# A change to a kernel

A Trainium2 kernel in raw Bass. Each change is traced through the code before it is run; then its result is given, and at the end why.

## The inputs

From the reference program:

~~~python
D_MODEL = 1024
BATCH = 1
SEQ = 512
DEPTH = 2
N_A = DEPTH // 2
N_B = DEPTH - N_A
N_VRES = max(N_A - 1, 0)
HEAD_DIM = 64
N_HEADS = D_MODEL // HEAD_DIM
D_FF = 4 * D_MODEL
DECAY_LORA = 64
AAA_LORA = 64
MV_LORA = 32
GATE_LORA = 160
Q_BLOCK = 128
N_MOD = 6
NORM_EPS = 1e-6
GN_EPS = 64e-5
L2_EPS = 1e-12
DEPTH_2 = 1
DN_HEADS = 8
DN_HEAD_DIM = 128
DN_WIDTH = DN_HEADS * DN_HEAD_DIM
CONV_K = 5
CHUNK = 64
MLA_HEADS = 8
Q_LORA = 512
KV_LORA = 256
NOPE_DIM = 128
ROPE_DIM = 64
V_DIM = 128
QK_DIM = NOPE_DIM + ROPE_DIM
MLA_WIDTH = MLA_HEADS * V_DIM
ROPE_THETA = 10000.0
N_EXPERTS = 16
CAPACITY_FACTOR = 2
D_EXPERT = 1024
N_BRANCHES = 2
EPS = 1e-6
IN_SPLITS = (3 * DN_WIDTH,
             DN_WIDTH,
             2 * DN_HEADS,
             2 * DN_HEADS,
             Q_LORA,
             KV_LORA,
             ROPE_DIM,
             N_BRANCHES * D_MODEL)
N_IN = sum(IN_SPLITS)
_drawn_inputs = setup_inputs
def setup_inputs(seed=0):
    out = dict(first_inputs(seed))
    for name, value in second_inputs(seed + 1).items():
        if name != "x":
            out[name + "_2"] = value
    return out
def setup_inputs(seed=0):
    import zlib
    import numpy as np
    out = dict(_drawn_inputs(seed))
    spreads = {}
    factors = {'rw_w1': 8.0,
     'rw_w2': 8.0,
     'rw_kk': 5.01,
     'rw_ka': 4.448,
     'rw_lnw': 4.926,
     'rw_lnb': 8.0,
     'kv_norm_g': 8.0,
     'kv_mod_b': 8.0,
     'kv_kg': 8.0,
     'fx_qg': 8.0,
     'final_g': 2.766,
     'b_mod_2': 3.941,
     'g_mix_2': 5.59,
     'a_log_2': 2.767,
     'dn_o_gain_2': 7.481,
     'q_gain_2': 8.0,
     'w_uq_2': 4.487,
     'kv_gain_2': 8.0,
     'g_ffn_2': 4.936}
    for name, (base, spread) in spreads.items():
        noise = np.random.default_rng([zlib.crc32(name.encode()), seed]).standard_normal(out[name].shape)
        drawn = base * np.exp(spread * noise) if base else spread * noise
        out[name] = __import__('jax').numpy.asarray(drawn.astype(out[name].dtype))
    for name, factor in factors.items():
        out[name] = (out[name] * factor).astype(out[name].dtype)
    return out
~~~

## The kernel

This version passes the check below. Parts that the changes do not touch are left out, as marked.

~~~python
import numpy as np
from contextlib import ExitStack
import concourse.bass as bass
from concourse import mybir
F32 = mybir.dt.float32
I32 = mybir.dt.int32
ALU = mybir.AluOpType
ACT = mybir.ActivationFunctionType
AX = mybir.AxisListType.X
P = 128
T = 512
D = 1024
KT = 8
EXPM05 = float(np.exp(-0.5))
MUL, ADD, SUB = ALU.mult, ALU.add, ALU.subtract
COPY, SQUARE, EXP, LN = ACT.Copy, ACT.Square, ACT.Exp, ACT.Ln
class Count:
    def __init__(self):
        self.n, self.at, self.known = 0, {}, False
# ... lines 20 to 24 left out
    def mark(self, *key):
        assert self.known or key not in self.at, key
        assert not self.known or self.at[key] == self.n, key
        self.at[key] = self.n
# ... lines 29 to 33 left out
        key = key if isinstance(key, tuple) else (key,)
# ... lines 35 to 40 left out
class Engine:
    def __init__(self, e):
        self.e, self.passed = e, {}
    def wait_ge(self, sem, value):
        if value > self.passed.get(id(sem), 0):
            self.passed[id(sem)] = value
            self.e.wait_ge(sem, value)
    def tt(self, o, x, y, op):
        return self.e.tensor_tensor(o, x, y, op)
    def ts(self, o, x, s1, s2, op0, op1):
        return self.e.tensor_scalar(o, x, s1, s2, op0, op1) if op1 is not None else self.e.tensor_scalar(o, x, s1, None, op0)
    def stt(self, o, x, s, y, op0, op1, **kw):
        return self.e.scalar_tensor_tensor(out=o, in0=x, scalar=s, in1=y, op0=op0, op1=op1, **kw)
    def mm(self, o, l, r, start, stop):
        return self.e.matmul(o, l, r, start=start, stop=stop, skip_group_check=True)
    def tr(self, o, i, ident):
        return self.e.transpose(o, i, ident)
    def act(self, o, i, func, scale=1.0, bias=0.0, accum=None):
        if accum is not None:
            return self.e.activation(o, i, func, bias=bias, scale=scale, accum_out=accum)
        return self.e.activation(o, i, func, bias=bias, scale=scale)
# ... lines 62 to 86 left out
def idle(n):
    for _ in range(n):
        yield
# ... lines 90 to 102 left out
def consts():
# ... lines 104 to 118 left out
    half = np.zeros((128, 1024))
# ... lines 120 to 123 left out
    lev64 = []
# ... lines 125 to 129 left out
    both = lambda lower, upper: np.where(up, upper, lower)
    out["d_incl"] = (i // 64 == j // 64) & both(j <= i, j >= i)
    f[:, 66], f[:, 67] = np.arange(128) < 64, np.arange(128) >= 64
    for n in range(2):
        f[:, 68 + n] = np.arange(128) % 4 == np.arange(128) % 64 // 32 * 2 + n
    for n in range(2):
        f[:, 68 + n] = np.arange(128) % 4 == np.arange(128) % 64 // 32 * 2 + n
    out["d_tri"] = np.concatenate([both(jj <= ii, jj >= ii), -1.0 * both(jj < ii, jj > ii)], axis=1)
    out["perm"] = np.concatenate([perm[:, 0:64], np.where(both(jj <= ii, jj >= ii), 0.0, -1e30)], axis=1)
# ... lines 139 to 146 stand in the diff
        out[f"r_lev{n}"] = np.concatenate(lev64[n:n + 2], axis=1)
    names = list(out)
    arr = np.concatenate([out[n].astype(np.float32) for n in names], axis=1)
    return {n: k for k, n in enumerate(names)}, arr, half[:16].astype(np.float32)
CON, _CARR, _PAIR = consts()
class Ring:
    def __init__(self, sems, first):
        self.sems, self.at, self.first = sems, {}, first
# ... lines 155 to 161 left out
        before, self.held[k] = self.held[k], key
        self.count[k] += 16 * parts
        self.at[key] = (k, self.count[k])
# ... lines 165 to 169 left out
def program(nc, a, out):
    ctx = ExitStack()
    with ctx:
        def sb(name, cols, dt=F32):
            return ctx.enter_context(nc.sbuf_tensor(name, [P, cols], dt))
        def new_sem(name):
            return ctx.enter_context(nc.semaphore(name))
        s_pe, s_dv, s_ac, s_gp = new_sem("pe_done"), new_sem("dve_done"), new_sem("act_done"), new_sem("pool_done")
        npe, ndv, nac, ngp = Count(), Count(), Count(), Count()
        s_in, s_x, s_park, s_pos, s_gate, s_gain, s_out = [new_sem(n) for n in ("s_in", "s_x", "s_park", "s_pos", "s_gate", "s_gain", "s_out")]
# ... lines 180 to 186 stand in the diff
        NCON = CON["r_mask"] * 128
# ... lines 188 to 190 left out
        ARENA = 29248
        A = sb("A", ARENA)
# ... lines 193 to 198 left out
        x3, h3 = kt(X[:, :]), kt(H[:, :])
# ... lines 200 to 203 left out
        def parity(n, rows=slice(0, P)):
            return C("iota")[rows, 68 + n:69 + n]
        def spread16(e, st, x, rows=slice(0, P)):
# ... lines 207 to 220 left out
        def parity(n, rows=slice(0, P)):
# ... lines 222 to 229 left out
        def C(name, n=128):
            k = CON[name] * 128
            return con[:, k:k + n]
# ... lines 233 to 242 left out
        def wv(k, off, rows, shape):
            n = int(np.prod(shape))
            assert off + n <= 2048
            v = W[rows[0]:rows[1], k * 2048 + off:k * 2048 + off + n] if k < NS else more[k - NS][rows[0]:rows[1], off:off + n]
            return v.rearrange("p (a b) -> p a b", a=shape[0]) if len(shape) == 2 else v
# ... lines 248 to 329 left out
        def pe_mod(pe, key, n, bc, after, late=0):
# ... lines 331 to 343 left out
        def ac_mod(ac, key, o, n, bc, late=0):
# ... lines 345 to 421 left out
        def ac_squares(ac, key, n, gain=None):
# ... lines 423 to 445 left out
        def ac_rstd(ac, key, b, eps=EPS):
# ... lines 447 to 493 left out
        def dv_norm(dv, key, g, sc):
            dv_gain(dv, gs, g, sc)
            dv.wait_ge(s_ac, nac["rstd", key])
            for k in range(KT):
                dv.tt(h3[:, k, :], x3[:, k, :], rstd, MUL).then_inc(s_dv, ndv("nx", key, k))
        def sp_proj(sp, key, w, nk, n, width=256):
            for n0 in range(0, n, width):
                wd = min(width, n - n0)
# ... lines 502 to 508 stand in the diff
                lk = ("pj", key, n0)
                k, there = ring[lk]
                pe.wait_ge(ring.sems[k], there)
                v = wv(k, 0, (0, P), (nk, wd))
                for c in range(0, wd, 128):
                    cw = min(128, wd - c)
                    b = banks[j % len(banks)]
                    if j >= len(banks):
                        pe.wait_ge(*emptied(j - len(banks)))
# ... lines 518 to 524 stand in the diff
                        npe.mark_next("free", *lk)
                    m.then_inc(s_pe, npe("pj", key, j))
                    j += 1
                    yield
        def dv_residual(dv, key, gate, n=KT):
# ... lines 530 to 532 left out
        cv = Carve()
# ... lines 534 to 560 left out
        def dv_mix(dv):
# ... lines 562 to 569 left out
            for i, (src, dst, j, c) in enumerate(((0, 0, 1, slice(0, 64)), (0, 0, 4, slice(64, 128)), (1, 1, 5, slice(0, 128)), (2, 2, 5, slice(0, 32)))):
                n = c.stop - c.start
                mu = col("rw_mu", 8 * j, 8).unsqueeze(2).broadcast_to([P, 8, n])
# ... lines 573 to 635 left out
        cv = Carve(3 * 4096 + 512 + 1024)
# ... lines 637 to 653 left out
        half = [slice(0, 64), slice(64, 128)]
        DECAY = EXPM05
        def rcon(name, off=0, n=64, rows=slice(0, P)):
            k = CON[name] * 128 - NCON + off
            return W[rows, 2048 * NS - 1024 + k:2048 * NS - 1024 + k + n]
        def over8(name, off):
            return rcon(name, off).unsqueeze(1).broadcast_to([P, 8, 64])
        def await_masks(e):
            k2, there = ring["lw2",]
# ... lines 663 to 668 stand in the diff
            return (ct + j) % 2
# ... lines 670 to 820 left out
                dv.e.tensor_tensor_scan(Lb[:, s], C("ones", 64), Lw[:, s], 0.0, MUL, ADD).then_inc(s_dv, ndv())
# ... lines 822 to 879 left out
            def each(b, l_, r_):
                for c in range(8):
                    for h in half:
                        m = pe.mm(bank8(b)[h, c, :], l_[h, c, :], r_[h, c, :], True, True)
                return m
# ... lines 885 to 1013 left out
                dv.e.tensor_copy(TT, bank8(x)).then_inc(s_dv, ndv("tt", ct, lev))
# ... lines 1015 to 1240 left out
            def both():
                for j in range(16):
                    load(sp, ("mw", l, j), *[(1024 * n, (0, P), (8, 128), rows128(up[:, 2048 * n + 128 * j:2048 * n + 128 * j + 128])) for n in range(2)])
                    yield
                    yield
                for n in range(4):
                    for c in range(4):
                        load(sp, ("mw", l, 16 + 4 * n + c), *[
                            (1024 * m + 512 * k, (0, P), (4, 128),
                             rows128(down[2048 * k + 512 * c:2048 * k + 512 * c + 512, 512 * m + 128 * n:512 * m + 128 * n + 128]))
                            for m in range(2) for k in range(2)])
                        yield
                        yield
# ... lines 1254 to 1284 left out
            def both():
                rhs = {1: h3[:, 0:4, lo], 2: h3[:, 4:8, lo], 3: h3[:, 4:8, hi], 4: xT[3], 5: xT[0], 6: xT[1], 7: xT[2]}
                for j in range(16):
                    yield from pe_seven(pe, l, j, j, rhs, True, True, of_h)
                    yield
                for n in range(4):
                    for c in range(4):
                        K1, K2 = slice(4 * c, 4 * c + 4), slice(16 + 4 * c, 20 + 4 * c)
                        rhs = {1: hid[:, K1, lo], 2: hid[:, K2, lo], 3: hid[:, K2, hi], 4: hid[:, K1, hi],
                               5: hT1[:, K1, :], 6: hT2[:, K1, :], 7: hT3[:, K1, :]}
                        def of_hid(p, kk):
                            if p in (1, 2, 3):
                                pe.wait_ge(s_gp, ngp["sq", l, 4 * c + kk + (0 if p == 1 else 16)])
                            elif p == 6:
                                pe.wait_ge(s_gp, ngp["hT2", l, c])
                            else:
                                pe.wait_ge(s_dv, ndv["hT", l, c, p])
                        yield from pe_seven(pe, l, 16 + 4 * n + c, 16 + n, rhs, c == 0, c == 3, of_hid)
                        yield
# ... lines 1304 to 1322 left out
            def both():
                for i in range(32):
                    g = i if i < 16 else 16 + (i - 16) // 4
                    if 1 <= i <= 16:
                        relu(i - 1)
                    if i < 16 or i % 4 == 3:
                        if g:
                            ac.wait_ge(s_dv, ndv["ua", l, g - 1])
                        ac.wait_ge(s_pe, npe["pr", l, i, 1])
                        ac.act(UA, BK[BANK[1]][:, lo], COPY).then_inc(s_ac, nac("r1", l, g))
                    yield
                    yield
# ... lines 1335 to 1352 left out
        def dv_sums(dv, l, i, S=SW):
# ... lines 1354 to 1366 left out
        def dv_unite(dv, l, g, i, j, far, gate=None, res=None, o3=hid, U=(UA, VA)):
# ... lines 1368 to 1413 left out
        def dv_mlp(dv, l, g, mod, *streams):
# ... lines 1415 to 1433 left out
            def both():
                for i in range(32):
                    if i == 16:
                        dv_turns(dv, l, 0)
                    if i < 31:
                        dv_sums(dv, l, i + 1)
                    if 16 <= i < 19:
                        dv_turns(dv, l, i - 15)
                    yield
                    if i < 16:
                        dv_unite(dv, l, i, i, i, 16)
                    elif i % 4 == 3:
                        dv_unite(dv, l, 16 + (i - 16) // 4, i, (i - 16) // 4, 4, g1, "dn" + l)
                    yield
# ... lines 1448 to 1454 left out
        def sp_sevens(sp, key, w, parts=range(4)):
            for i in parts:
                load(sp, ("mw", key, i), *[(1024 * n, (0, P), (8, 128), rows128(w[:, 512 * n + 128 * i:512 * n + 128 * i + 128])) for n in range(2)])
        def pe_sevens(pe, key, src3, there_, rm):
            S, T, _ = rm
# ... lines 1460 to 1482 left out
        def ac_sevens(ac, key, rm, norm=None):
# ... lines 1484 to 1500 left out
        def dv_far(dv, key, src3, rm):
            T = rm[1]
# ... lines 1503 to 1513 left out
        cv = Carve()
        KZ, VV_, QZ = cv(8192), cv(4096), cv(8192)
        HQ = cv(4096)
        kz, qz = [v.rearrange("p (h t) -> p h t", h=16) for v in (KZ, QZ)]
# ... lines 1518 to 1524 left out
        Eu = [HQ[:, 512 * n:512 * n + 512] for n in range(4)]
        PTu = [HQ[:, 2048 + 512 * n:2560 + 512 * n] for n in range(4)] + [cv(512) for _ in range(3)]
        SCB = [BK[b] for b in (5, 2, 0, 1)]
# ... lines 1528 to 1533 stand in the diff
            return v.unsqueeze(1).broadcast_to([P, 4, 16])
# ... lines 1535 to 1538 left out
        def pe_tok(pe, key, src3, n, banks, emptied, between=None):
# ... lines 1540 to 1571 left out
        def pe_headproj(pe, key, src3, normed, last=True):
# ... lines 1573 to 1598 left out
        UNITS = [(ct, u) for ct in range(8) for u in (((0, 3, 0),), ((1, 3, 0),), ((0, 2, 0), (0, 0, 384)), ((1, 2, 0), (1, 0, 384)), ((0, 1, 0), (1, 1, 256)))]
# ... lines 1600 to 1648 left out
        def pe_score(pe, n):
            ct, subs = UNITS[n]
# ... lines 1651 to 1661 stand in the diff
            b = BK[3 + n % 2]
            pe.wait_ge(s_dv, ndv["dg", n, "u"])
# ... lines 1664 to 1669 left out
            m.then_inc(s_pe, npe("tu", n))
        def pe_values(pe, ct):
# ... lines 1672 to 1674 left out
            turned = [(PTu[n % 7], s) for n in range(5 * ct, 5 * ct + 5) for s in UNITS[n][1]]
# ... lines 1676 to 1683 left out
        def ac_fox(ac, sh):
# ... lines 1685 to 1705 left out
            for n in range(-3, NU):
                if n + 3 < NU:
                    ac_exp(ac, n + 3)
                if n >= 0:
                    ac.wait_ge(s_pe, npe["tu", n])
# ... lines 1711 to 1713 left out
        def ac_exp(ac, n):
            ct, subs = UNITS[n]
            if n >= 4:
                ac.wait_ge(s_pe, npe["tu", n - 4])
# ... lines 1718 to 1724 stand in the diff
            dv_gain(dv, gsq, col("norm_mix_g1", 0, 8), mod1[:, 8:16])
            for k in range(KT):
                dv.tt(hq3[:, k, :], x3[:, k, :], rstd, MUL).then_inc(s_dv, ndv("nx", "mix1", k))
            dv.ts(qgain, col("fx_qg"), 0.125, None, MUL, None).then_inc(s_dv, ndv())
# ... lines 1729 to 1764 left out
            dv.ts(g1, mod1[:, 16:24], 1.0, None, ADD, None).then_inc(s_dv, ndv("g1", "wo1"))
            dv.wait_ge(s_dv, ndv.n)
            dv_sevens(dv, "wo1", WO1_ROOM, gate=g1, res="wo1")
        def dv_max(dv, n):
            ct, subs = UNITS[n]
# ... lines 1770 to 1784 stand in the diff
                m = dv.ts(e, e, s[:, 4 * i + 2:4 * i + 3], None, MUL, None)
                m.then_inc(s_dv, ndv("dg", n, "u") if i == len(subs) - 1 else ndv())
        def gp_fox(gp):
# ... lines 1788 to 1790 left out
            for i, h in enumerate((half[1], half[0])):
# ... lines 1792 to 1797 stand in the diff
                m.then_inc(s_gp, ngp() if i == 0 else ngp("qz"))
                gp.wait_ge(s_gp, ngp.n)
        cv = Carve()
        OD = cv(4096)
        od3 = kt(OD)
# ... lines 1803 to 1808 stand in the diff
        DNRs = [pair8(cv(1024)) for _ in range(2)]
        tok8 = lambda v: v.rearrange("p (s d) -> p s d", s=8)
        VTs, KTs, OOs = [[tok8(cv(1024)) for _ in range(2)] for _ in range(3)]
        DTTs = [c8(cv(512)) for _ in range(2)]
        DTM, DAM = cv(512), cv(512)
        DT, DA = c8(DTM), c8(DAM)
        DXI, DXTMP = DTM[:, 0:256].rearrange("p (i c) -> p i c", i=16), DTM[:, 256:320]
        EB = pair8(cv(1024))
        E_, DG_ = c8(cv(512)), c8(cv(512))
        O_, OQ = cv(512), cv(512)
# ... lines 1819 to 1824 stand in the diff
        ggs = mods[:, 209:217]
        cw = col("conv_w_2", 0, 120).rearrange("p (c j) -> p c j", c=24)
        def dcon(name, off=0, rows=slice(0, P)):
            k = CON[name] * 128 + off
# ... lines 1829 to 1834 stand in the diff
            sp_small(sp, "ba", win[:, 4096:4128], 32)
# ... lines 1836 to 1873 left out
        def ac_gates2(ac):
# ... lines 1875 to 1879 left out
            ac.act(TB, TB, EXP, scale=-1.0).then_inc(s_ac, nac())
            ac.wait_ge(s_ac, nac.n)
            ac.act(TB, TB, LN, bias=1.0).then_inc(s_ac, nac("tb"))
# ... lines 1883 to 1885 left out
            ac.act(GCs, gc[:, 0, :, :], COPY).then_inc(s_ac, nac("gcs"))
            for n in range(2):
                ac.act(EGL[n], gc[:, 2 + n, :, :], EXP).then_inc(s_ac, nac() if n == 0 else nac("egl"))
            ac.wait_ge(s_dv, ndv["eks"])
# ... lines 1890 to 1895 stand in the diff
# ... lines 1896 to 1900 left out
            for k in range(KT):
                dv.stt(h3[:, k, :], x3[:, k, :], ggs[:, k:k + 1], rstd, MUL, MUL).then_inc(s_dv, ndv("nx", "mix2", k))
# ... lines 1903 to 1936 left out
        def gp_xnormed(gp, hd):
            yield from idle(20)
            for k in {5: (0, 1, 2), 6: (3, 4, 5), 7: (6, 7)}.get(hd, ()):
# ... lines 1940 to 1942 left out
                gp.ts(x3[:, k, :], x3[:, k, :], col("final_g", k), None, MUL, None).then_inc(s_gp, ngp("xf", k))
            yield from idle(12)
        def sp_dfetch(sp, hd):
            src = [rows128(win[:, b0 + hd * 128:b0 + hd * 128 + 128]) for b0 in (0, 1024, 2048, 3072)]
# ... lines 1947 to 1952 stand in the diff
            n = 0
            for slot in range(32):
                for n in range(n, n + DFILL.get(slot, 0)):
                    i, kk = divmod(n, KT)
# ... lines 1957 to 1959 left out
                    if kk == 0:
# ... lines 1961 to 1964 left out
                        if hd == 0 and i == 2:
# ... lines 1966 to 1972 stand in the diff
# ... lines 1973 to 1988 left out
        def dv_dfetch(dv, hd):
            RW = RWs[hd % 2]
# ... lines 1991 to 2007 left out
        def pe_dprep(pe, hd, left):
            RW = RWs[hd % 2]
# ... lines 2010 to 2023 stand in the diff
        def gp_dprep(gp, hd):
            if hd:
                gp.wait_ge(s_pe, npe["dg", hd - 1])
            else:
                gp.wait_ge(s_dv, ndv["gates"])
            gp.tt(DG_, per_chunk(GG2[:, :, hd]), dover8("d_tri"), MUL).then_inc(s_gp, ngp("dg", hd))
# ... lines 2030 to 2039 left out
        def ac_dprep(ac, hd):
            RW, QK = RWs[hd % 2], QKs[hd % 3]
# ... lines 2042 to 2069 left out
        def dv_dprep(dv, hd):
            RW, QK = RWs[hd % 2], QKs[hd % 3]
# ... lines 2072 to 2083 left out
            dv.ts(RW[0], BK[3][:, :], 1e-6, None, ADD, None).then_inc(s_dv, ndv("dvar", hd, 0))
# ... lines 2085 to 2091 left out
        def pe_dscores(pe, hd, left):
# ... lines 2093 to 2103 stand in the diff
                        m = pe.mm(BK[b][h, 128 * j:128 * j + 128], src[:, chunk_of(n, 4 * q + j), :], C("ident"), True, True)
                return m
            pe.wait_ge(s_dv, ndv["dkn", hd])
            if hd:
                pe.wait_ge(s_dv, ndv["dtt", hd - 1, 5])
# ... lines 2109 to 2117 left out
            def tokens(n):
                b = 1 + n % 2
                pe.wait_ge(*left[b])
                turn(vf if n < 2 else QK[:, :, 0, :], b, n % 2).then_inc(s_pe, npe("dtok", hd, n))
                left[b] = (s_ac, nac["dtok", hd, n]) if n < 2 else (s_dv, ndv["dtok", hd, n])
# ... lines 2123 to 2144 stand in the diff
            yield from idle(2)
            gp.wait_ge(s_dv, ndv["draw", hd])
            gp.tt(m8, m8, dover8("d_eye"), ADD).then_inc(s_gp, ngp("dm", hd))
# ... lines 2148 to 2155 left out
        def ac_dscores(ac, hd):
# ... lines 2157 to 2167 left out
            for k in range(2):
                for h, i in zip(half, ("p i c -> p c i", "p i c -> p i c")):
# ... lines 2170 to 2178 stand in the diff
            yield
# ... lines 2180 to 2203 left out
            dv.e.transpose(by16(DT), of16(TT.rearrange("p c t -> p (c t)"))).then_inc(s_dv, ndv("dt", hd, 3))
            dv.wait_ge(s_dv, ndv.n)
            dv.e.transpose(by16(TT), of16(DAM)).then_inc(s_dv, ndv("dtt", hd, 3))
            def tokens(n):
                dv.wait_ge(s_pe, npe["dtok", hd, n])
                q = slice(4 * n - 8, 4 * n - 4)
                m = dv.tt(KTs[hd % 2][:, q, :], BK[1 + n % 2][:, :].rearrange("p (s d) -> p s d", s=4),
                          BEK[:, q, hd:hd + 1].broadcast_to([P, 4, 128]), MUL)
                m.then_inc(s_dv, ndv("dtok", hd, n))
# ... lines 2213 to 2232 stand in the diff
            VT, KTk = VTs[hd % 2], KTs[hd % 2]
            def inner(s):
                if s:
# ... lines 2236 to 2243 stand in the diff
            pe.wait_ge(s_ac, nac["dtok", hd, 1])
            for s in range(8):
                SS = SSs[s % 2]
                if s:
# ... lines 2248 to 2254 stand in the diff
                    pe.wait_ge(s_dv, ndv["dx", hd, s])
                    pe.wait_ge(s_ac, nac["dqs", hd, s])
                elif hd:
                    pe.wait_ge(s_dv, ndv["ds", hd - 1, 7])
                for h in half:
                    m = pe.mm(BK[6][h, 0:128], TT[h, s, :], XS2[h, :] if s else VT[h, 0, :], True, True)
                m.then_inc(s_pe, npe("du2", hd, s))
                if s:
                    inner(s - 1)
# ... lines 2264 to 2271 stand in the diff
                yield
                yield
            npe.mark("dheaded", hd)
        def ac_dchain(ac, hd):
            OO = OOs[hd % 2]
            for s in range(8):
                if s == 0 and hd >= 2:
# ... lines 2279 to 2285 stand in the diff
                    ac.wait_ge(s_pe, npe["drk", hd, s - 2])
                elif hd:
                    ac.wait_ge(s_pe, npe["drk", hd - 1, 6 + s])
                ac.act(U2s[s % 2], BK[6][:, 0:128], COPY).then_inc(s_ac, nac("du2", hd, s))
                yield from idle(3)
        def dv_dchain(dv, hd):
            OO, VT = OOs[hd % 2], VTs[hd % 2]
# ... lines 2293 to 2325 left out
        def pe_dpost(pe, hd, left):
            OO = OOs[hd % 2]
            yield
            pe.wait_ge(s_dv, ndv["doo", hd, 7])
            pe.wait_ge(*left[1])
# ... lines 2331 to 2349 stand in the diff
            ac.wait_ge(s_pe, npe["dot", hd])
# ... lines 2351 to 2355 left out
            ac.act(OQ, O_, SQUARE).then_inc(s_ac, nac("dosq", hd))
# ... lines 2357 to 2389 left out
        def pe_dgate(pe):
            pe.wait_ge(s_ac, nac["dq", 7, 3])
            for j in range(8):
# ... lines 2393 to 2396 left out
                pe.wait_ge(ring.sems[k], there)
# ... lines 2398 to 2404 stand in the diff
# ... lines 2405 to 2439 left out
        cv = Carve(4096)
# ... lines 2441 to 2444 left out
        cv.at = 16064
# ... lines 2446 to 2448 left out
        cv.at = 21184
# ... lines 2450 to 2462 left out
        LATS = (("cq", cq3, 4, "q_gain_2", RQ, 4), ("ck", ck3, 2, "kv_gain_2", RK, 5))
        def sp_mla(sp):
# ... lines 2465 to 2472 left out
            for p in range(4):
                k = claim(sp, ("uq", p), 4)
                for e in range(2):
                    c = (2 * p + e) * 192
                    sp.dma(wv(k, 512 * e, (0, P), (4, 128)), rows128(a["w_uq_2"][:, c:c + 128])).then_inc(ring.sems[k], 16)
                    sp.dma(wv(k, 1024, (0, P), (4, 128))[:, :, half[e]], rows128(a["w_uq_2"][:, c + 128:c + 192])).then_inc(ring.sems[k], 16)
# ... lines 2479 to 2481 left out
# ... lines 2482 to 2488 stand in the diff
            pe.wait_ge(s_dv, ndv["dov", 7])
            run(pe_proj(pe, "ck", h3, KT, 256, (2, 1), lambda j: (s_ac, nac["ck", j])))
            k, there = ring["kr",]
            v = wv(k, 0, (0, P), (8, 128))
# ... lines 2493 to 2544 left out
        def dv_mla(dv):
# ... lines 2546 to 2562 left out
            for j in range(8):
# ... lines 2564 to 2568 left out
                if j in (3, 4):
                    key, src, nk, g, r, b = LATS[j - 3]
# ... lines 2571 to 2789 left out
        cv = Carve()
        HT = cv(4096)
# ... lines 2792 to 2806 left out
        ot = HT.rearrange("p (t d) -> p t d", t=4)
        FF = [("w_gate_2", 0), ("w_up_2", 0)] + [x for pr in range(7) for x in
                                                 (("w_gate_2", pr + 1), ("w_down_2", pr), ("w_up_2", pr + 1))] + [("w_down_2", 7)]
        def pe_var_tok(pe, key, b, parts=range(2)):
# ... lines 2811 to 3147 left out
            dv.e.tensor_tensor_scan(WKb, C("ones", 1)[0:16].broadcast_to([16, 512]), SMb, -1.0, MUL, ADD).then_inc(s_dv, ndv("rk16"))
# ... lines 3149 to 3311 left out
    return np.ascontiguousarray(np.concatenate(out, axis=1))
# ... lines 3313 to 3333 left out
~~~

## The check

Each version is built for the chip and then run in the instruction-level simulator with its race detector on. The run must end, and the outputs must be finite and agree with the reference within bounds. A version can fail by a data race, a semaphore race, a deadlock, NaN or inf, wrong values, a read of memory that it has not written, or a refusal by the build. The simulator fills memory that was never written with NaN and refuses most reads of bytes that still belong to an earlier tile. The race detector takes semaphore waits and drains, with what follows from them, as order. Queue order serves between TensorE's matmuls and transposes, except in the row-tile case below; on another engine it does not order a compute instruction's write after an earlier compute instruction's read, whatever the distance. It also counts as data races, when nothing orders them, two engines on one PSUM bank and 32-partition quadrant, reads included; two matmuls from different row tiles of one tiling mode into one bank and quadrant; and two Pool instructions in which different Q7 cores both read or both write the same 16 partitions, the cores being counted from each operand's start partition. A wait on an engine's compute instruction covers its earlier compute instructions. Most reads of SBUF or PSUM bytes last written under another tensor's name are refused, padding included.

## Change 1, to the kernel above

~~~diff
--- before.py
+++ after.py
@@ -139,8 +139,8 @@
     above0 = (jj == ii) | ((jj // 2 == ii // 2) & (jj > ii))
     out["d_eye"] = np.concatenate([jj == ii, both(below0, above0)], axis=1)
     turned = [np.tile(m[:64].T, (2, 1)) for m in lev64]
-    for n in range(0, 6, 2):
-        out[f"d_lev{n}"] = np.concatenate([both(lev64[q], turned[q]) for q in (n, n + 1)], axis=1)
+    for n in (4, 5):
+        out[f"d_lev{n}"] = np.concatenate([both(lev64[n], turned[n]), both(turned[n], lev64[n])], axis=1)
     out["r_mask"] = np.concatenate([jj < ii, jj <= ii], axis=1)
     out["r64"] = np.concatenate([jj == ii, (jj == ii) - 1.0 / 64], axis=1)
     for n in range(0, 6, 2):
@@ -180,7 +180,8 @@
         NS, MORE = 5, 10
         ring = Ring([new_sem(f"w{k}_landed") for k in range(NS + MORE)], NS)
         more = []
-        BK = [ctx.enter_context(nc.psum_tensor(f"bank{i}", [P, 512], F32)) for i in range(8)]
+        LEVELS = ctx.enter_context(nc.psum_tensor("banks345", [P, 1536], F32))
+        BK = [LEVELS[:, 512 * (i - 3):512 * (i - 3) + 512] if 3 <= i <= 5 else ctx.enter_context(nc.psum_tensor(f"bank{i}", [P, 512], F32)) for i in range(8)]
         X = sb("X", 4096)
         H = sb("H", 4096)
         W = sb("W", NS * 2048)
@@ -502,7 +503,7 @@
                 load(sp, ("pj", key, n0), (0, (0, P), (nk, wd), rows128(w[:, n0:n0 + wd])))
                 for c in range(0, wd, 128):
                     yield
-        def pe_proj(pe, key, src3, nk, n, banks, emptied, normed=None, width=256, steps=False):
+        def pe_proj(pe, key, src3, nk, n, banks, emptied, normed=None, width=256, steps=False, cut=128):
             j = 0
             for n0 in range(0, n, width):
                 wd = min(width, n - n0)
@@ -518,7 +519,9 @@
                     for kk in range(nk):
                         if j == 0 and normed is not None:
                             pe.wait_ge(s_ac, nac["nm", normed, kk])
-                        m = pe.mm(BK[b][0:cw, :], v[:, kk, c:c + cw], src3[:, kk, :], kk == 0, kk == nk - 1)
+                        for c0 in range(0, cw, cut):
+                            c1 = min(c0 + cut, cw)
+                            m = pe.mm(BK[b][c0:c1, :], v[:, kk, c + c0:c + c1], src3[:, kk, :], kk == 0, kk == nk - 1)
                         if steps and kk < nk - 1:
                             yield
                     if c + 128 >= wd:
@@ -663,6 +666,31 @@
             e.wait_ge(ring.sems[k2], there)
         def bank8(b):
             return c8(BK[b][:, :])
+        def in_two(b, part):
+            return LEVELS[:, 512 * (b - 3):512 * (b - 3) + 1024].rearrange("p (b q c t) -> p q b c t", b=2, q=2, t=64)[:, part, :, :, :]
+        def by_four(v):
+            return v.rearrange("p (b c) t -> p b c t", b=2)
+        def pe_four(pe, b, part, l_, r_):
+            o = in_two(b, part)
+            for j in range(4):
+                for h in half:
+                    pe.mm(o[h, 0, j, :], l_(h, j), r_(h, j), True, True)
+                for h, other in zip(half, half[::-1]):
+                    m = pe.mm(o[other, 1, j, :], l_(h, 4 + j), r_(h, 4 + j), True, True)
+            return m
+        def pe_two(pe, b, part, l_, r_):
+            o = in_two(b, part)
+            for c in range(8):
+                for h in half:
+                    m = pe.mm(o[h, c // 4, c % 4, :], l_(h, c), r_(h, c), True, True)
+            return m
+        def at(v):
+            return lambda h, c: v[h, c, :]
+        def turned_at(v, x):
+            return lambda h, c: v[h, c, :] if c < 4 else x[h, c - 4, :]
+        def ac_exchange(ac, o, x):
+            ac.act(o[half[0], :, :], x[half[1], 4:8, :], COPY).then_inc(s_ac, nac())
+            return ac.act(o[half[1], :, :], x[half[0], 4:8, :], COPY)
         def per_chunk(v):
             return v.unsqueeze(2).broadcast_to([P, 8, 64])
         def fbank(ct, j):
@@ -1528,6 +1556,7 @@
         smu = [cv(8) for _ in range(4)]
         qgain, gsq = mods[:, 184:185], mods[:, 209:217]
         UF = A[:, 28160:28672]
+        LATER = A[:, 28672:29184]
         assert cv.at <= 28160
         OG_ROOM, WO1_ROOM = room(QZ[:, 0:4096], QZ[:, 4096:8192], UF), room(KZ[:, 0:4096], QZ[:, 0:4096], UF)
         def bc4(v):
@@ -1651,11 +1680,10 @@
             b = SCB[n % 4]
             pe.wait_ge(s_dv, ndv["hn", "q", max(ct, min(n + 4, 7) if n else 0)])
             if n >= 4:
-                pe.wait_ge(s_ac, nac["eu", n - 4])
+                pe.wait_ge(s_dv, ndv["mu", n - 4, len(UNITS[n - 4][1]) - 1])
             for h, qt, o in subs:
                 hd, w = 2 * ct + h, 128 * qt + 128
-                pe.mm(b[:, o:o + w], qz[:, hd, qt * 128:qt * 128 + 128], kz[:, hd, 0:w], True, False)
-                m = pe.mm(b[:, o + w - 128:o + w], C("ident"), C("neg"), False, True)
+                m = pe.mm(b[:, o:o + w], qz[:, hd, qt * 128:qt * 128 + 128], kz[:, hd, 0:w], True, True)
             m.then_inc(s_pe, npe("su", n))
         def pe_weights(pe, n):
             ct, subs = UNITS[n]
@@ -1718,7 +1746,7 @@
             ac.wait_ge(s_dv, ndv["mu", n, len(subs) - 1])
             for i, (h, qt, o) in enumerate(subs):
                 w = 128 * qt + 128
-                m = ac.act(Eu[n % 4][:, o:o + w], SCB[n % 4][:, o:o + w], EXP, bias=smu[n % 4][:, 4 * i:4 * i + 1], accum=smu[n % 4][:, 4 * i + 1:4 * i + 2])
+                m = ac.act(Eu[n % 4][:, o:o + w], Eu[n % 4][:, o:o + w], EXP, scale=-1.0, bias=smu[n % 4][:, 4 * i:4 * i + 1], accum=smu[n % 4][:, 4 * i + 1:4 * i + 2])
                 m.then_inc(s_ac, nac("eu", n) if i == len(subs) - 1 else nac())
         def dv_fox(dv):
             dv_norm(dv, "kv", col("kv_norm_g", 0, 8), modk[:, 8:16])
@@ -1770,15 +1798,19 @@
             dv.wait_ge(s_pe, npe["su", n])
             if n >= 4:
                 dv.wait_ge(s_dv, ndv["dg", n - 4, "u"])
+                dv.wait_ge(s_pe, npe["tu", n - 4])
+            dv.wait_ge(s_gp, ngp["later"])
             for i, (h, qt, o) in enumerate(subs):
-                m = dv.e.tensor_reduce(smu[n % 4][:, 4 * i:4 * i + 1], SCB[n % 4][:, o:o + 128 * qt + 128], AX, ALU.max, negate=True)
+                w = 128 * qt + 128
+                m = dv.e.tensor_tensor_reduce(out=Eu[n % 4][:, o:o + w], in0=SCB[n % 4][:, o:o + w], in1=LATER[:, 512 - w:512], scale=-1.0, scalar=3.0e38,
+                                              op0=ADD, op1=ALU.min, accum_out=smu[n % 4][:, 4 * i:4 * i + 1])
                 m.then_inc(s_dv, ndv("mu", n, i))
         def dv_diagonal(dv, n):
             ct, subs = UNITS[n]
             s = smu[n % 4]
             dv.wait_ge(s_ac, nac["eu", n])
-            for i in range(len(subs)):
-                dv.e.reciprocal(s[:, 4 * i + 2:4 * i + 3], s[:, 4 * i + 1:4 * i + 2]).then_inc(s_dv, ndv())
+            w = 4 * len(subs) - 3
+            dv.e.reciprocal(s[:, 2:2 + w:4], s[:, 1:1 + w:4]).then_inc(s_dv, ndv())
             dv.wait_ge(s_dv, ndv.n)
             for i, (h, qt, o) in enumerate(subs):
                 e = Eu[n % 4][:, o:o + 128 * qt + 128]
@@ -1792,6 +1824,10 @@
                 m = gp.e.memset(kz[h, i:16:2, :], 0.0)
                 m.then_inc(s_gp, ngp() if i == 0 else ngp("kz"))
                 gp.wait_ge(s_gp, ngp.n)
+            gp.e.memset(LATER[:, 0:384], 0.0).then_inc(s_gp, ngp())
+            gp.wait_ge(s_gp, ngp.n)
+            gp.ts(LATER[:, 384:512], C("neg"), 1.0, None, MUL, None).then_inc(s_gp, ngp("later"))
+            gp.wait_ge(s_gp, ngp.n)
             gp.wait_ge(s_pe, npe["pr", "og", 3, 4])
             for i, h in enumerate((half[1], half[0])):
                 m = gp.e.memset(qz[h, i:16:2, :], 1.0)
@@ -1803,6 +1839,7 @@
         step8 = lambda v: v.rearrange("p (s h) -> p s h", s=8)
         BE, GG2, GCs, EG, NEG, EKS, BEK, TA, TB = [step8(cv(64)) for _ in range(9)]
         EGL = [step8(cv(64)) for _ in range(2)]
+        EGX = TB
         win = a["w_in_2"]
         ea = mods[:, 185:201]
         QKs = [pair8(cv(1024)) for _ in range(3)]
@@ -1819,6 +1856,7 @@
         RWs = [[cv(512) for _ in range(3)] for _ in range(2)]
         SSs = [[cv(128) for _ in range(2)] for _ in range(2)]
         XS2, U2s = cv(128), [cv(128) for _ in range(2)]
+        DTX = cv(256).rearrange("p (c t) -> p c t", c=4)
         PB = SM[:, 0:516]
         geps, EPS2 = mods[:, 176:184], mods[:, 222:223]
         R1_, V2_, SQG = A[:, 25600:26112], A[:, 26112:26624], A[:, 28672:29184]
@@ -1829,6 +1867,8 @@
             return con[rows, k:k + 64]
         def dover8(name, off=0):
             return dcon(name, off).unsqueeze(1).broadcast_to([P, 8, 64])
+        def dlev(n):
+            return C(f"d_lev{n}").rearrange("p (b t) -> p b t", b=2).unsqueeze(2).broadcast_to([P, 2, 4, 64])
         def chunk_of(n, s):
             return 7 - s if n else s
         def sp_gates(sp):
@@ -1890,6 +1930,8 @@
             ac.act(EKS, EKS, EXP).then_inc(s_ac, nac("eks"))
             ac.wait_ge(s_ac, nac["gcs"])
             ac.act(EG, GCs, EXP).then_inc(s_ac, nac("eg"))
+            for h, other in zip(half, half[::-1]):
+                ac.act(EGX[h, :, :], GCs[other, :, :], EXP).then_inc(s_ac, nac())
             ac.act(BE, ba[:, :, 0, :], ACT.Sigmoid).then_inc(s_ac, nac("be"))
             yield
         def dv_gates(dv):
@@ -1947,6 +1989,10 @@
             for i in range(2):
                 load(sp, ("dq", hd, i), (0, (0, P), (8, 128), src[2 * i]), (1024, (0, P), (8, 128), src[2 * i + 1]))
         DFILL = {2: 2, 4: 2, 5: 1, 6: 1, 8: 2, 10: 2, 12: 2, 14: 2, 16: 2, 18: 2, 20: 2, 22: 2, 24: 2, 26: 2, 28: 2, 30: 2, 31: 2}
+        def pe_halves(pe, b, l_, r_, start, stop):
+            for h in half:
+                m = pe.mm(b[h, :], l_[:, h], r_, start, stop)
+            return m
         def fetched(hd, i):
             return 0 if hd else i
         def pe_dfetch(pe, hd, left):
@@ -1966,7 +2012,7 @@
                             pe_gates2(pe)
                     if hd == 0 and i == 0:
                         pe.wait_ge(s_ac, nac["nm", "mix2", kk])
-                    m = pe.mm(BK[b][:, :], v[:, kk, :], h3[:, kk, :], kk == 0, kk == 7)
+                    m = pe_halves(pe, BK[b], v[:, kk, :], h3[:, kk, :], kk == 0, kk == 7)
                     if kk == 7:
                         if i % 2:
                             npe.mark_next("free", "dq", hd, i // 2)
@@ -2010,14 +2056,14 @@
             yield from idle(3)
             pe.wait_ge(s_gp, ngp["dg", hd])
             pe.wait_ge(*left[1])
-            pe.mm(BK[1][:, :], C("blk"), DG_, True, True).then_inc(s_pe, npe("dg", hd))
+            pe_halves(pe, BK[1], C("blk"), DG_, True, True).then_inc(s_pe, npe("dg", hd))
             left[1] = (s_dv, ndv["dge", hd])
             yield
             yield from idle(3)
             for i in (1, 0):
                 pe.wait_ge(s_ac, nac["dsq", hd, i])
                 pe.wait_ge(*((s_dv, ndv["dsb", hd - 1, i]) if hd else left[3]))
-                pe.mm(BK[3 + i][:, :], C("ones"), RW[i], True, True).then_inc(s_pe, npe("dss", hd, i))
+                pe_halves(pe, BK[3 + i], C("ones"), RW[i], True, True).then_inc(s_pe, npe("dss", hd, i))
                 if i:
                     yield
             yield from idle(24)
@@ -2093,11 +2139,6 @@
             QK, TT = QKs[hd % 3], DTTs[hd % 2]
             m8 = DNRs[hd % 2][:, :, 0, :]
             vf = c8(RWs[hd % 2][2])
-            def each(b, l_, r_):
-                for s in range(8):
-                    for h in half:
-                        m = pe.mm(bank8(b)[h, s, :], l_[h, s, :], r_[h, s, :], True, True)
-                return m
             def turn(src, b, q):
                 for j in range(4):
                     for n, h in enumerate(half):
@@ -2123,22 +2164,22 @@
             yield from idle(9)
             for n in range(4):
                 tokens(n)
-                yield from idle(4 if n < 3 else 2)
+                yield from idle(4 if n < 3 else 1)
             pe.wait_ge(s_gp, ngp["dm", hd])
             pe.wait_ge(s_dv, ndv["dt", hd, 3])
-            each(3, m8, DT).then_inc(s_pe, npe("du", hd, 4))
-            yield from idle(2)
-            pe.wait_ge(s_dv, ndv["dtt", hd, 3])
+            pe_four(pe, 3, 0, at(m8), at(DT)).then_inc(s_pe, npe("du", hd, 4))
+            yield from idle(3)
+            pe.wait_ge(s_ac, nac["dtx", hd])
             pe.wait_ge(s_dv, ndv["da", hd, 4])
-            each(4, TT, DA).then_inc(s_pe, npe("dt", hd, 4))
-            each(3, DA, TT).then_inc(s_pe, npe("dtt", hd, 4))
-            yield from idle(2)
+            pe_four(pe, 3, 1, turned_at(TT, DTX), at(DA)).then_inc(s_pe, npe("dt", hd, 4))
+            pe_two(pe, 3, 0, at(DA), turned_at(TT, DTX)).then_inc(s_pe, npe("dtt", hd, 4))
+            yield
             pe.wait_ge(s_ac, nac["dt", hd, 4])
-            each(4, m8, DT).then_inc(s_pe, npe("du", hd, 5))
-            yield from idle(2)
+            pe_four(pe, 3, 1, at(m8), at(DT)).then_inc(s_pe, npe("du", hd, 5))
+            yield from idle(3)
             pe.wait_ge(s_dv, ndv["dtt", hd, 4])
             pe.wait_ge(s_dv, ndv["da", hd, 5])
-            each(4, DA, TT).then_inc(s_pe, npe("dtt", hd, 5))
+            pe_four(pe, 3, 0, at(DA), at(TT)).then_inc(s_pe, npe("dtt", hd, 5))
             yield from idle(3)
         def gp_dscores(gp, hd):
             m8 = DNRs[hd % 2][:, :, 0, :]
@@ -2170,9 +2211,12 @@
                     m = ac.act(of16(TTf)[h, :, 16 * k:16 * k + 16], DXI[h, :, :].rearrange(i), COPY, scale=parity(k, h))
                     m.then_inc(s_ac, nac() if k == 0 or h == half[0] else nac("det", hd))
             tokens(1)
-            yield from idle(8)
+            yield from idle(3)
+            ac.wait_ge(s_dv, ndv["dtt", hd, 3])
+            ac_exchange(ac, DTX, DTTs[hd % 2]).then_inc(s_ac, nac("dtx", hd))
+            yield from idle(5)
             ac.wait_ge(s_pe, npe["dt", hd, 4])
-            ac.act(DT, bank8(4), COPY).then_inc(s_ac, nac("dt", hd, 4))
+            ac.act(by_four(DT), in_two(3, 1), COPY).then_inc(s_ac, nac("dt", hd, 4))
             yield from idle(6)
         def dv_dscores(dv, hd):
             TT, NR = DTTs[hd % 2], DNRs[hd % 2]
@@ -2213,20 +2257,20 @@
             yield from idle(5)
             dv.wait_ge(s_pe, npe["du", hd, 4])
             dv.wait_ge(s_dv, ndv["dtt", hd, 3])
-            dv.tt(DA, bank8(3), dover8("d_lev4"), MUL).then_inc(s_dv, ndv("da", hd, 4))
+            dv.tt(by_four(DA), in_two(3, 0), dlev(4), MUL).then_inc(s_dv, ndv("da", hd, 4))
             yield from idle(2)
             tokens(2)
             dv.wait_ge(s_pe, npe["dtt", hd, 4])
-            dv.e.tensor_copy(TT, bank8(3)).then_inc(s_dv, ndv("dtt", hd, 4))
+            dv.e.tensor_copy(by_four(TT), in_two(3, 0)).then_inc(s_dv, ndv("dtt", hd, 4))
             yield from idle(2)
             dv.wait_ge(s_pe, npe["du", hd, 5])
             dv.wait_ge(s_pe, npe["dtt", hd, 4])
-            dv.tt(DA, bank8(4), dover8("d_lev4", 64), MUL).then_inc(s_dv, ndv("da", hd, 5))
+            dv.tt(by_four(DA), in_two(3, 1), dlev(5), MUL).then_inc(s_dv, ndv("da", hd, 5))
             yield
             tokens(3)
             yield
             dv.wait_ge(s_pe, npe["dtt", hd, 5])
-            dv.e.tensor_copy(TT, bank8(4)).then_inc(s_dv, ndv("dtt", hd, 5))
+            dv.e.tensor_copy(by_four(TT), in_two(3, 0)).then_inc(s_dv, ndv("dtt", hd, 5))
             yield from idle(2)
         def pe_dchain(pe, hd):
             QK, NR, TT = QKs[hd % 3], DNRs[hd % 2], DTTs[hd % 2]
@@ -2236,8 +2280,8 @@
                     pe.wait_ge(s_dv, ndv["doo", hd, s - 1])
                 elif hd:
                     pe.wait_ge(s_dv, ndv["doo", hd - 1, 7])
-                for h in half:
-                    m = pe.mm(BK[7][h, 0:128], NR[h, s, 1, :], U2s[s % 2][h, :], True, True)
+                for h, other in zip(half, half[::-1]):
+                    m = pe.mm(BK[7][other, 0:128], NR[h, s, 1, :], U2s[s % 2][h, :], True, True)
                 m.then_inc(s_pe, npe("drk", hd, s))
             pe.wait_ge(s_dv, ndv["dtt", hd, 5])
             pe.wait_ge(s_dv, ndv["dtok", hd, 3])
@@ -2248,7 +2292,8 @@
                     pe.wait_ge(s_dv, ndv["ds", hd, s])
                     for i in range(2):
                         for n, h in enumerate(half):
-                            m = pe.mm(BK[5 + i][h, 128 * i:128 * i + 128], QK[:, chunk_of(n, s), i, :], SS[n], True, True)
+                            o = half[1 - n] if i else h
+                            m = pe.mm(BK[5 + i][o, 128 * i:128 * i + 128], QK[:, chunk_of(n, s), i, :], SS[n], True, True)
                         m.then_inc(s_pe, npe(("dks", "dqs")[i], hd, s))
                 yield
                 if s:
@@ -2264,8 +2309,9 @@
                 yield
                 pe.wait_ge(s_ac, nac["du2", hd, s])
                 if s < 7:
-                    for n, h in enumerate(half):
-                        m = pe.mm(BK[5 + n][:, 256:384], KTk[h, s, :], U2s[s % 2][h, :], True, True)
+                    for d in half:
+                        for n, h in enumerate(half):
+                            m = pe.mm(BK[5 + n][d, 256:384], KTk[h, s, d], U2s[s % 2][h, :], True, True)
                     m.then_inc(s_pe, npe("dds", hd, s))
                 else:
                     inner(7)
@@ -2279,7 +2325,7 @@
                     ac.wait_ge(s_pe, npe["dot", hd - 2])
                 if s:
                     ac.wait_ge(s_pe, npe["dqs", hd, s])
-                    ac.act(OO[:, s, :], BK[6][:, 128:256], COPY, scale=EG[:, s, hd:hd + 1]).then_inc(s_ac, nac("dqs", hd, s))
+                    ac.act(OO[:, s, :], BK[6][:, 128:256], COPY, scale=EGX[:, s, hd:hd + 1]).then_inc(s_ac, nac("dqs", hd, s))
                 yield
                 ac.wait_ge(s_pe, npe["du2", hd, s])
                 if s >= 2:
@@ -2331,19 +2377,19 @@
             pe.wait_ge(*left[2])
             for s in range(8):
                 for n, h in enumerate(half):
-                    m = pe.mm(bank8(1 + n)[:, chunk_of(n, s), :], OO[h, s, :], dcon("d_eye", rows=h), True, True)
+                    m = pe.mm(bank8(1 + n)[:, chunk_of(n, s), :], OO[half[1 - n], s, :], dcon("d_eye", rows=half[1 - n]), True, True)
             m.then_inc(s_pe, npe("dot", hd))
             left[1], left[2] = (s_ac, nac["dof", hd]), (s_dv, ndv["dof", hd])
             yield from idle(5)
             pe.wait_ge(s_ac, nac["dosq", hd])
             pe.wait_ge(*left[2])
-            pe.mm(BK[2][:, :], C("ones"), OQ, True, True).then_inc(s_pe, npe("doss", hd))
+            pe_halves(pe, BK[2], C("ones"), OQ, True, True).then_inc(s_pe, npe("doss", hd))
             left[2] = (s_dv, ndv["dov", hd])
             yield from idle(13)
             if hd == 4:
                 pe.wait_ge(s_gp, ngp["sumx", 7])
                 pe.wait_ge(s_ac, nac["gdr", 1])
-                pe.mm(BK[0][:, :], C("ones"), SQG, True, True).then_inc(s_pe, npe("ssx"))
+                pe_halves(pe, BK[0], C("ones"), SQG, True, True).then_inc(s_pe, npe("ssx"))
             yield from idle(13)
         def ac_dpost(ac, hd):
             yield from idle(2)
@@ -2398,7 +2444,7 @@
                 if j:
                     pe.wait_ge(s_ac, nac["gdr", j - 1])
                 for kk in range(8):
-                    m = pe.mm(BK[0][:, :], wv(k, 0, (0, P), (8, 256))[:, kk, j % 2 * 128:j % 2 * 128 + 128], h3[:, kk, :], kk == 0, kk == 7)
+                    m = pe_halves(pe, BK[0], wv(k, 0, (0, P), (8, 256))[:, kk, j % 2 * 128:j % 2 * 128 + 128], h3[:, kk, :], kk == 0, kk == 7)
                     if kk < 7:
                         yield
                 if j % 2:
@@ -2482,7 +2528,7 @@
             sp_small(sp, "router", a["w_router_2"], 16)
             sp_sevens(sp, "wout", a["w_out_2"])
         def pe_cq(pe):
-            return pe_proj(pe, "cq", h3, KT, 512, (3, 4, 5, 6), lambda j: (s_ac, nac["cq", j]), steps=True)
+            return pe_proj(pe, "cq", h3, KT, 512, (3, 4, 5, 6), lambda j: (s_ac, nac["cq", j]), steps=True, cut=64)
         def pe_mla(pe, cq):
             pe.wait_ge(s_dv, ndv["doo", 7, 7])
             run(cq)
~~~

### Trace

1. The hunks in order.
- `consts`: blocks `d_lev0/2/4` become `d_lev4`, `d_lev5`, 128 columns each.
- `LEVELS`, `BK`: banks 3, 4, 5 become slices of one 1536-column PSUM tensor.
- `pe_proj`: argument `cut`, which splits output partitions.
- Helpers `in_two`, `by_four`, `pe_four`, `pe_two`, `at`, `turned_at`, `ac_exchange`.
- Fox: `LATER` = A[28672:29184]; `pe_score` loses the mask matmul and waits for `mu`; `ac_exp` works in place on `Eu`; `dv_max` becomes a fused reduce; `dv_diagonal` gets one strided reciprocal; `gp_fox` fills `LATER`.
- `EGX` = `TB`, `DTX` = 256 more columns, `dlev`, EGX activations in `ac_gates2`.
- `pe_halves` in dfetch, dprep, dpost and dgate.
- `pe_dscores`, `ac_dscores`, `dv_dscores`: levels 4 and 5 now use banks 3 and 4 through `in_two`, plus signal `dtx`.
- `pe_dchain`, `ac_dchain`, `pe_dpost`: directions swapped between partition halves; `dds` split over M.
- `pe_cq`: `cut=64`.

2. Constants. One block fewer moves `NCON` down by 128. `rcon` subtracts `NCON`, so its offset stays relative to `r_mask`. `dlev(n)` views 128 columns as `[P, 2, 4, 64]`: b=0 holds the natural mask, b=1 the mask with halves swapped. Every printed `d_lev` use has moved to `dlev`.

3. PSUM size. 1536 fp32 are 6144 bytes, three banks; five others make eight. `LEVELS[:, 512*(i-3):...]` gives whole banks for i = 3, 4, 5, and further indexing such as `BK[b][0:cw, :]` remains valid on an AP.

4. `pe_proj` with `cut=64`: cw=128 gives c0 = 0 and 64, M=64 each. Does `start` on the second half clear the first? The Trainium skill's PSUM page puts the zero region at bank × quadrants written; partitions 0-63 and 64-127 are disjoint quadrants. With `cut=128` and cw=32 there is one matmul, as before. `pe_halves` follows the same argument: K stays 128, so there is one row tile, and `then_inc` sits on the later matmul.

5. Fox. `LATER[:, 0:384]` is zero and 384:512 is `neg`. For w=128 the slice is 384:512; for w=512 it is 0:512, with the mask over the last 128. The intended result is -(score+mask), with minimum -max; `EXP` with scale=-1 and bias=-max gives exp(score-max). `dv_max` waits for `later` and for `tu` n-4 before overwriting `Eu[n % 4]`. `pe_score` waits for the last `mu` of n-4, the only remaining reader of `SCB[n % 4]`. The operands are one PSUM and one SBUF input, with output in SBUF. Earlier owners of A[28672:29184] lie in omitted lines.

6. Reciprocal: one sub gives w=1, column 2 from column 1. Two subs give w=5, columns 2 and 6 from 1 and 5. These are the columns `dv_diagonal` reads.

7. EGX over `TB`. Is `TB` still needed? The printed lines form ln(1+exp(-TB)) and signal `tb`; its reader is omitted. The EGX writes come after `ac.wait_ge(s_dv, ndv["eks"])`. EGX is read after the wait for `dqs`; the PE had waited for `nac["dtok", hd, 1]`, a later ACT count, so the ACT write is ordered before the ACT read.

8. Swapped chain. For direction n, `dqs` goes to `BK[6][half[1-n]]`, scaled by `EGX[half[1-n]]` = exp(GCs[half[n]]). `inner` puts direction h in `BK[7][other]`. `pe_dpost` reads `OO[half[1 - n]]` for n. These agree.

9. `dds` row tiles. `KTk[h, s, d]` makes K=64, M=64. For n=1, row tile 1 writes `BK[6][half[0]]`, where `du2` wrote from row tile 0 in the same mode. `pe.wait_ge(s_ac, nac["du2", hd, s])` orders `du2` first. The next `du2` waits for `dx` of s+1, and the PE has first waited for `ds` of s+1. The DV lines producing that state are omitted, but the state update needs `dds`. No fault is shown here.

10. Map of `in_two(3, part)`: columns 0:1024 of `LEVELS` as `(b q c t)` with b=2, q=2, c=4, t=64. Bank stride is 512 and q stride 256. Part 0 is columns 0:256 of bank 3 and of bank 4; part 1 is columns 256:512 of bank 3 and of bank 4. Both parts therefore occupy both banks. Before the change `dt` was in bank 4 and `dtt` of level 4 in bank 3.

11. Layout values. `pe_four` puts chunks 4-7 in the opposite half, so `DA` of level 4 is swapped there. `turned_at(TT, DTX)` supplies matching halves. `dt` 4 by `pe_four` swaps back, so `DT` is natural. `dtt` 4 by `pe_two` leaves TT swapped. `du` 5 is swapped, and `dtt` 5 by `pe_four` returns to natural. The values are right if nothing collides.

12. Level 4, hd=0. The PE waits for `dtx` and `da`, then issues `pe_four(pe, 3, 1, ...)` with `npe("dt", hd, 4)`, and directly `pe_two(pe, 3, 0, ...)` with `npe("dtt", hd, 4)`. No wait stands between them. ACT runs `ac.wait_ge(s_pe, npe["dt", hd, 4])` and then `ac.act(by_four(DT), in_two(3, 1), COPY)`, reading banks 3 and 4 on all partitions. The 16 `pe_two` matmuls write banks 3 and 4 on all quadrants. Does anything order ACT's read against them? ACT's wait ends at `dt`, before `pe_two`; the PE waits for `nac["dt", hd, 4]` only after `pe_two`. Neither direction is ordered. The different columns do not help: the Trainium skill's PSUM page says a different address in the same bank × quadrant still collides.

13. The next pair. After `nac["dt", hd, 4]` the PE issues `du` 5 with `pe_four(pe, 3, 1, ...)`, while DV, after `npe["dtt", hd, 4]`, copies `in_two(3, 0)` from the same two banks. The PE waits for `ndv["dtt", hd, 4]` only before `dtt` 5. The same conflict occurs between PE and DV.

14. Row tiles. `dt` 4 writes bank 4 at half 0 from row tile 1 (`o[other, 1, j]`, h = half 1). `pe_two` at c=4 writes bank 4 at half 0 from row tile 0. Both are 64×64 tiles with no wait between them. Queue order does not serve across row tiles, so this pair is a race inside TensorE. It holds too between `pe_two` and `du` 5, where the printed wait covers only `dt`.

15. The same lines execute for every head. The cross-bank pairs are missing orderings in the code, independent of yield placement. Fox and gates come earlier, but no printed fault stands there; omitted are the old users of `LATER` and the reader of `TB`. The forecast is a data race at level 4 of `pe_dscores` in the first head: `pe_two` against the immediately preceding `pe_four` in bank 4, and `pe_two` against the ACT copy of `DT` in banks 3 and 4. The PE/DV pair of step 13 ranks after them.

Verdict before the run: it fails with a data race (chance of passing: 5 in 100).

### Result

The version failed with a data race.

~~~text
PsumBankConflict: PSUM bank conflict (core 0): PE WRITE(banks345) and the earlier PE WRITE(banks345) both use PSUM bank 1, partitions 0-31, and nothing orders them: the earlier instruction is PE instruction #6027 and engine PE is only synchronized with PE instructions through #6003. PSUM collision: two Tensor Engine matmuls from different row tiles (stationary operands at SBUF partitions 64 and 0, tiling mode 64x64) write the same PSUM bank quadrant (partitions 0-63 and 0-63) without ordering. The PE array runs different row tiles of one tiling mode concurrently; on trn2 this is NRT error 1004 (PSUM_COLLISION) at 4 or more fp32 columns per matmul and silently wrong sums at 1-2 columns.
Prior Instruction I-17817 :  PE Matmult out=[dt.float32@banks345_set+960:[[1536, 64], [1, 64]]] in=[dt.float32@A_set+1889920:[[29248, 64], [1, 64]], dt.float32@A_set+1897216:[[29248, 64], [1, 64]]] start_tensor_calc=True stop_tensor_calc=True tile_size=(64, 64) tile_position=(64, 0)  update:S[pe_done]++1
Current Instruction I-17826 :  PE Matmult out=[dt.float32@banks345_set+512:[[1536, 64], [1, 64]]] in=[dt.float32@A_set+25152:[[29248, 64], [1, 64]], dt.float32@A_set+17856:[[29248, 64], [1, 64]]] start_tensor_calc=True stop_tensor_calc=True tile_size=(64, 64) tile_position=(0, 0) 
~~~

## Trying a fix

Step 14 found it: I-17817 at +960 is the last `dt` 4 matmul, row tile 64; I-17826 at +512 is `pe_two` at c=4, row tile 0. A repair must also close steps 12 and 13: every write to the shared banks must follow the preceding readout.

~~~diff
--- before.py
+++ after.py
@@ -2173,10 +2173,11 @@
             pe.wait_ge(s_dv, ndv["da", hd, 4])
             pe_four(pe, 3, 1, turned_at(TT, DTX), at(DA)).then_inc(s_pe, npe("dt", hd, 4))
+            yield
+            pe.wait_ge(s_ac, nac["dt", hd, 4])
             pe_two(pe, 3, 0, at(DA), turned_at(TT, DTX)).then_inc(s_pe, npe("dtt", hd, 4))
             yield
-            pe.wait_ge(s_ac, nac["dt", hd, 4])
+            pe.wait_ge(s_dv, ndv["dtt", hd, 4])
             pe_four(pe, 3, 1, at(m8), at(DT)).then_inc(s_pe, npe("du", hd, 5))
-            yield from idle(3)
-            pe.wait_ge(s_dv, ndv["dtt", hd, 4])
+            yield from idle(2)
             pe.wait_ge(s_dv, ndv["da", hd, 5])
             pe_four(pe, 3, 0, at(DA), at(TT)).then_inc(s_pe, npe("dtt", hd, 5))
~~~

ACT's `dt` copy waits for `dt` 4 and now precedes `pe_two`; DV's `dtt` 4 copy waits for `pe_two` and now precedes `du` 5. Both waits order the row tiles as well as the readers, and `da` 5 already separates `du` 5 from `dtt` 5. The yield total is unchanged. The new risk is a deadlock through the left-out interleaving, or a later fault in the swapped chain; both look less likely than a pass. Chance of passing: 77 in 100.

The patched version passed the check.

The run confirms that the reordered waits close the race and that the yields cause no deadlock in the simulator; the patched version was not run on a chip. The patch cures the fault and keeps the two-bank layout. It gives up two overlaps: `pe_two` no longer runs beside ACT's `DT` copy, nor `du` 5 beside DV's `TT` copy. No other printed place needs mending. The other hunks passed only together.

## Why change 1 failed

The rule is in the message, the check's text and the Trainium skill's PSUM page: different row tiles of one tiling mode need ordering within a bank and quadrant, and disjoint columns do not help. Before the change each partition half of banks 3 and 4 kept one row tile in these levels, and `dt` 4 and `dtt` 4 had a bank each.

Nothing in the failed version keeps a chip from such a collision: each matmul has 64 fp32 columns, above the 4 at which the message gives error 1004. Whether the named pair would overlap on a chip depends on timing, since eight `pe_two` matmuls into bank 3 stand between them.

The trace in hindsight. Step 14 decided it: its first pair is exactly the named one. Its second pair, `pe_two` against `du` 5, and the ACT and DV overlaps of steps 12 and 13 were not reported, since the check stopped at the first conflict; the patched version orders all of them. Step 15 calls the pairs independent of yield placement. The printed lines show this for `pe_two` against `dt` 4; before the ACT copy, and between `pe_two` and `du` 5, stand yields, where waits from the left-out interleaving could add order. Steps 5 and 7 left old users of `LATER` and the reader of `TB` open on left-out lines, and step 9 the DV lines. Those changes stay in the patched version, which passed, and that settles them for the simulator only.

To carry over. When PSUM outputs are re-packed, tabulate bank, output quadrants, row tile and tiling mode for each group of matmuls, and the bank and quadrants of each readout. Wherever two row tiles of one mode, or two engines, meet in one bank and quadrant, look for a wait, direct or through others, or an explicit drain, that orders them.
